# A change to a kernel

A Trainium2 kernel in Tile. Each change is traced through the code before it is run; then its result is given, and at the end why.

## The inputs

From the reference program:

~~~python
D_MODEL = 1024
BATCH = 1
SEQ = 512
DEPTH = 1
HEAD_DIM = 64
MEM_LEN = 256
GRID_W = 64
NA_HEADS = D_MODEL // (2 * HEAD_DIM)
NA_WIN_ROWS = 8
NA_WIN_COLS = 16
DIL_PAIRS = ((128, 1), (512, 4), (2048, 16))
DIL_GROUPS = len(DIL_PAIRS)
DIL_HEADS_PER_GROUP = D_MODEL // (4 * HEAD_DIM)
DIL_HEADS = DIL_GROUPS * DIL_HEADS_PER_GROUP
DIL_BLOCK = 128
MEM_HEADS = 4
T5_BUCKETS = 32
T5_MAX_DIST = 1024
N_GROUPS = 4
EXPERTS_PER_GROUP = 8
N_EXPERTS = N_GROUPS * EXPERTS_PER_GROUP
TOP_K = 2
D_EXPERT = D_MODEL // 2
MOE_BLOCK = 256
EPS = 1e-6
NEG_INF = -1e30
NA_W = NA_HEADS * HEAD_DIM
DIL_W = DIL_HEADS * HEAD_DIM
DIL_OUT_W = DIL_HEADS_PER_GROUP * HEAD_DIM
MEM_W = MEM_HEADS * HEAD_DIM
IN_COLS = 3 * NA_W + 3 * DIL_W + MEM_W
MIX_W = NA_W + DIL_OUT_W + MEM_W
IN_SPLITS = (NA_W, 2 * NA_W, 3 * NA_W, 3 * NA_W + DIL_W, 3 * NA_W + 2 * DIL_W, 3 * NA_W + 3 * DIL_W)
kernel_name = 'hybrid_natten_dilated_memory_hmoe_encoder'
_drawn_inputs = setup_inputs
def setup_inputs(seed: int = 0) -> dict:
    key = jax.random.key(seed)
    ks = jax.random.split(key, 18)
    f32 = jnp.float32
    def nrm(k, shape, sc):
        return jax.random.normal(k, shape, f32) * sc
    L = DEPTH
    return {
        'x': nrm(ks[0], (BATCH, SEQ, D_MODEL), 1.0),
        'mem': nrm(ks[1], (BATCH, MEM_LEN, D_MODEL), 1.0),
        'g_mix': 1.0 + nrm(ks[2], (L, D_MODEL), 0.02),
        'w_in': nrm(ks[3], (L, D_MODEL, IN_COLS), D_MODEL ** -0.5),
        'qk_gain': 1.0 + nrm(ks[4], (L, 3, 2, HEAD_DIM), 0.02),
        'na_rpb': nrm(ks[5], (L, NA_HEADS, 2 * NA_WIN_ROWS - 1, 2 * NA_WIN_COLS - 1), 0.1),
        't5_table': nrm(ks[6], (T5_BUCKETS, DIL_HEADS), 0.1),
        'g_mem': 1.0 + nrm(ks[7], (L, D_MODEL), 0.02),
        'w_mem_kv': nrm(ks[8], (L, D_MODEL, 2 * MEM_W), D_MODEL ** -0.5),
        'w_out': nrm(ks[9], (L, MIX_W, D_MODEL), MIX_W ** -0.5),
        'g_ffn': 1.0 + nrm(ks[10], (L, D_MODEL), 0.02),
        'w_r1': nrm(ks[11], (L, D_MODEL, N_GROUPS), D_MODEL ** -0.5),
        'b_r1': nrm(ks[12], (L, N_GROUPS), 0.01),
        'w_r2': nrm(ks[13], (L, D_MODEL, N_EXPERTS), D_MODEL ** -0.5),
        'b_r2': nrm(ks[14], (L, N_EXPERTS), 0.01),
        'w1': nrm(ks[15], (L, N_EXPERTS, D_MODEL, D_EXPERT), D_MODEL ** -0.5),
        'w3': nrm(ks[16], (L, N_EXPERTS, D_MODEL, D_EXPERT), D_MODEL ** -0.5),
        'w2': nrm(ks[17], (L, N_EXPERTS, D_EXPERT, D_MODEL), D_EXPERT ** -0.5),
    }
def setup_inputs(seed=0):
    import zlib
    import numpy as np
    out = dict(_drawn_inputs(seed))
    spreads = {}
    factors = {'g_mix': 3.76,
     'qk_gain': 4.464,
     'na_rpb': 2.933,
     't5_table': 3.163,
     'g_mem': 8.0,
     'b_r1': 23.648,
     'b_r2': 31.448,
     'g_ffn': 8.0}
    for name, (base, spread) in spreads.items():
        noise = np.random.default_rng([zlib.crc32(name.encode()), seed]).standard_normal(out[name].shape)
        drawn = base * np.exp(spread * noise) if base else spread * noise
        out[name] = jnp.asarray(drawn.astype(out[name].dtype))
    for name, factor in factors.items():
        out[name] = (out[name] * factor).astype(out[name].dtype)
    return out
~~~

## The kernel

This version passes the check below. Parts that the changes do not touch are left out, as marked.

~~~python
import math
from contextlib import ExitStack
import numpy as np
import concourse.bass as bass
import concourse.tile as tile
from concourse import mybir
from concourse.act_sets import SETS
from concourse.masks import make_identity
from concourse._compat import with_exitstack
F32 = mybir.dt.float32
F32R = mybir.dt.float32r
BF16 = mybir.dt.bfloat16
I32 = mybir.dt.int32
U32 = mybir.dt.uint32
AF = mybir.ActivationFunctionType
ALU = mybir.AluOpType
AX = mybir.AxisListType
PS = bass.MemoryType.PSUM
DR = bass.MemoryType.DRAM
P = 128
S = 512
D = 1024
KT = D // P
M = 256
NE = 32
NPAIR = 16
CAP = 64
FAR = 1024
F = 512
EPS = 1e-6
NEG = -1e30
RING = "k2 b q k1 h h g g m m h h d e j k v w".split()
AGAIN = ["k0", "va"] + RING
LN_EXP = [s.name for s in SETS].index("natural_log_exp_and_others")
NA_KEYS = ((64, 248), (0, 248), (0, 248), (0, 192))
NA_COL = (0, 184, 184, 432)
QA, KA, VA, QD, KD, VD, QM = 0, 512, 1024, 1536, 2304, 3072, 3840
@with_exitstack
def tile_encoder(ctx: ExitStack, tc, x, mem, g_mix, g_mem, g_ffk, w_in, w_kv, w_out, gains,
                 na_tab, dil_tab, w_r, b_r, w1, w3, w2, out):
    nc = tc.nc
    V = nc.vector
    cst = ctx.enter_context(tc.tile_pool(name="cst", bufs=1))
    drp = ctx.enter_context(tc.tile_pool(name="drp", bufs=1, space=DR))
    gov = drp.tile([S, NE], F32, name="gov")
    xd = drp.tile([S, D], F32, name="xd")
    man = ExitStack()
    man.enter_context(tc.manual_schedule())
    def xtile(name, n=D):
        return cst.tile([P, 4, n], F32, name=name, tag="x", padded_shape=[P, 4, D])
    rk = ctx.enter_context(tc.tile_pool(name="rk", bufs=1))
    big = ctx.enter_context(tc.tile_pool(name="big", bufs=1))
    BUFS = {"q": 1, "g": 2, "h": 4, "b": 1, "m": 2, "k0": 1, "k1": 1, "k2": 1, "va": 1}
    x_sb = xtile("x_sb")
    gx = cst.tile([P, KT], F32, name="gx")
    gm = cst.tile([P, KT], F32, name="gm")
    gfk = cst.tile([P, 2, KT], F32, name="gfk")
    gn = cst.tile([P, 6], F32, name="gn")
    nc.scalar.add_instruction(mybir.InstLoadActFuncSet(
        name=nc.get_next_instruction_name(), engine=mybir.EngineType.Activation, ins=[], outs=[],
        act_func_set_id=LN_EXP))
    nc.scalar.dma_start(gx, g_mix)
    nc.scalar.dma_start(gn, gains)
    nc.scalar.dma_start(gm, g_mem)
    ident = cst.tile([P, P], F32, name="ident")
    make_identity(nc, ident)
    keep = ExitStack()
    r1 = keep.enter_context(tc.tile_pool(name="r1", bufs=1))
    def granule(kind, name, dt=F32):
        return big.tile([P, 4, 512], dt, name=name, tag=kind, bufs=BUFS[kind])
    att_stack = ExitStack()
    r3 = att_stack.enter_context(tc.tile_pool(name="r3", bufs=1, side="right"))
    for tag, n in (("kvm", 4), ("qTm", 4), ("dtmp", 2), ("vt", 2), ("vt", 2)):
        r3.tile([P, n * 256], F32, name="place", tag=tag, bufs=2 if tag == "vt" else 1)
    r2 = att_stack.enter_context(tc.tile_pool(name="r2", bufs=1, side="right"))
    wr = r2.tile([P, KT, 36], F32, name="wr")
    br = r2.tile([P, 36], F32, name="br")
    ps_stack = ExitStack()
    ps = ps_stack.enter_context(tc.tile_pool(name="ps", bufs=1, space=PS))
    def bank(tag, bufs, name):
        return ps.tile([P, 512], F32, name=name, tag=tag, bufs=bufs)
    NPT = 3
    pts, lgs = [0], set()
    def pt(name):
        pts[0] += 1
        return bank("pt", NPT, name)
    def pt_wait(n=1):
        while pts[0] > NPT - n:
            yield
            yield
    def lg_wait(*js):
        while any(j in lgs for j in js):
            yield
            yield
        lgs.update(js)
    active, soft_q, out_q = [], [], []
    urgency = {}
    def start(q):
        if q and q[0][0]():
            g = q.pop(0)[1]
            active.append(g)
            urgency[g] = 0
    def advance(g):
        try:
            u = next(g)
            urgency[g] = 5 if u is None else u
        except StopIteration:
            active.remove(g)
    def phase():
        for g in sorted(active, key=lambda g: urgency.get(g, 5)):
            advance(g)
    def join(g):
        active.append(g)
        advance(g)
    def step(products=None, before=None):
        pts[0] = 0
        lgs.clear()
        start(out_q)
        start(out_q)
        start(soft_q)
        phase()
        if products:
            products()
        phase()
        if before:
            before()
    def rstd_ops(st):
        return [
            ("V", 0.07, lambda: V.tensor_scalar(st[:, 1], st[:, 0], 1.0 / D, EPS, op0=ALU.mult, op1=ALU.add)),
            ("A", 0.1, lambda: nc.scalar.activation(st[:, 2], st[:, 1], AF.Ln)),
            ("A", 0.1, lambda: nc.scalar.activation(st[:, 2], st[:, 2], AF.Exp, scale=-0.5)),
            ("V", 0.07, lambda: V.tensor_mul(st[:, 3], st[:, 2], st[:, 2])),
            ("V", 0.07, lambda: V.tensor_mul(st[:, 3], st[:, 3], st[:, 1])),
            ("V", 0.07, lambda: V.tensor_scalar(st[:, 3], st[:, 3], -0.5, 1.5, op0=ALU.mult, op1=ALU.add)),
            ("V", 0.07, lambda: V.tensor_mul(st[:, 3], st[:, 3], st[:, 2])),
        ]
    def rstd_end(st):
        for _, _, op in rstd_ops(st):
            op()
        return st[:, 3]
    NW, NG = 7, 18
    first_w = granule("q", "wq", F32R)
    for tag in [f"mix{a}{c}" for a in range(3) for c in "hl"] + [f"w{i}" for i in range(4, 2 * NW)] + ["mix3h", "mix3l"]:
        r1.tile([P, 512], F32R, name="place", tag=tag)
    slots = [2 * NW - (8 * NG + 16) % (2 * NW)]
    def pieces(n):
        def piece():
            i = slots[0] % (2 * NW)
            slots[0] += 1
            t = first_w[:, i] if i < 4 else r1.tile([P, 512], F32R, name="wp", tag=f"w{i}")
            return t.rearrange("p (a b) -> p a b", b=n)
        return [piece(), piece()]
    def halves(src, dst, eng=None):
        nc.scalar.activation(dst[0], src, AF.Copy)
        (eng or nc.gpsimd).tensor_sub(dst[1], src, dst[0])
        return dst
    amid, rows_ready = {}, []
    class Group:
        def __init__(self, src, col, post, order="nat", steps=4, rows=None, dims=False):
            self.src, self.col, self.post, self.order, self.steps, self.dims = src, col, post, order, steps, dims
            self.left, self.rows = steps, hT if rows is None else rows
            self.hi, self.lo = [], []
        @property
        def done(self):
            return self.left == 0
        def load(self, parts=1):
            self.raw = granule("g", "wc").rearrange("p a (b c) -> p (a b) c", c=2 * P)
            src = self.src[:, self.col:self.col + 2 * P].rearrange("(k p) c -> p k c", p=P)
            for i in range(0, KT, KT // parts):
                ks = slice(i, i + KT // parts)
                nc.sync.dma_start(self.raw[:, ks], src[:, ks])
        def split(self, q, eng=None):
            s = self.raw[:, 2 * q:2 * q + 2]
            h, l = halves(s, pieces(2 * P), eng)
            for k in range(2):
                self.hi.append(h[:, k])
                self.lo.append(l[:, k])
        def tokens(self, a):
            if self.order == "rot":
                return [slice(a * P - 64, a * P + 64)] if a else [slice(0, 64), slice(S - 64, S)]
            return [slice(a * P, (a + 1) * P)]
# ... lines 182 to 203 left out
    def by_col(t):
        return t.rearrange("p (c r) -> p r c", r=8)
    def by_row(t):
        return t.rearrange("p (r c) -> p r c", r=8)
    def by_tok(t):
        return t.rearrange("p (s j) -> p s j", j=4)
    def places(dst, src, a, order, rot):
        n = a * P
        if order == "cls":
            return [(dst.rearrange("p (j s) -> p s j", j=4)[:, 32 * a:32 * a + 32], by_tok(src))]
        if order == "col":
            d, s = by_col(dst)[:, 2 * a:2 * a + 2], src.rearrange("p (r c) -> p r c", r=2)
            return [(d[:, :, 8:64], s[:, :, 0:56]), (d[:, :, 0:8], s[:, :, 56:64])] if rot else [(d, s)]
        if not rot:
            return [(dst[:, n:n + P], src)]
        if a == 3:
            return [(dst[:, n + 64:n + P], src[:, 0:64]), (dst[:, 0:64], src[:, 64:P])]
        return [(dst[:, n + 64:n + P + 64], src)]
    def qk_post(g, a, p, gi, order, rot, fac, dst):
# ... lines 223 to 225 left out
        sq = r2.tile([P, 2 * P], F32, name="sq", tag="sq", bufs=1)
        raw = r2.tile([P, 4, 64], F32, name="raw", tag="raw", bufs=4)
        w = r2.tile([P, 3, 4], F32, name="rw", tag="rw", bufs=5)
# ... lines 229 to 255 left out
    def v_post(g, a, p, fac, dst):
        yield
        yield 1
        nc.scalar.activation(dst, p[:, 0:2 * P], AF.Copy, scale=fac(a))
        g.left -= 1
    def v_edge(g, p):
        yield
        yield 1
        nc.scalar.activation(box_v["d"][0:64, 0, 0:256], p[0:64, 0:256], AF.Copy, scale=fac[0:64, 0, 0, 0:1])
        nc.scalar.activation(box_v["e"][0:64], p[0:64, 256:512].rearrange("p (h d) -> p h d", h=2), AF.Copy,
                             scale=fac[0:64, 2, 0, 0:1])
        g.left -= 1
    def v_turn(g, b, p, order, fac, dst):
        yield
        yield 0
        vt = r3.tile([P, S], F32, name="vt", tag="vt", bufs=2)
# ... lines 272 to 288 left out
    def logits(qT, kT, q0, ks):
        lg = [bank(f"lg{j}", 1, f"lg{j}") for j in range(2)]
        for k0, n, c0 in ks:
            for j in range(2):
                nc.tensor.matmul(lg[j][:, c0:c0 + n], qT[j * 64:(j + 1) * 64, q0:q0 + P],
                                 kT[j * 64:(j + 1) * 64, k0:k0 + n], start=True, stop=True)
        return lg
    def softmax(lg, bias, lo, hi, pr, st, fill=True):
# ... lines 297 to 308 left out
    def chunks(hi):
        return [(c, min(P, hi - c)) for c in range(0, hi, P)]
    def transpose_p(pr, cs):
        q = pt("pT")
        for j in range(2):
            for n, (c, w) in enumerate(cs):
                o = (j * len(cs) + n) * P
                nc.tensor.transpose(q[:w, o:o + P], pr[:, j, c:c + w], ident)
        return q
    def evict_p(q, cs):
        m = len(cs)
        sv = r2.tile([P, 4, P], F32, name="pTs", tag="pT", bufs=2)[:, 0:2 * m].rearrange("p (j c) q -> p j c q", c=m)
        qv = q[:, 0:2 * m * P].rearrange("p (j c q) -> p j c q", j=2, c=m)
        if all(w == P for c, w in cs):
            V.tensor_copy(sv, qv)
        else:
            for n, (c, w) in enumerate(cs):
                V.tensor_copy(sv[:w, :, n], qv[:w, :, n])
        return sv
    def pv(acc, sv, v, cs):
        for n, (c, w) in enumerate(cs):
            for j in range(2):
                nc.tensor.matmul(acc[j * 64:(j + 1) * 64, :], v(n, j)[:w, :], sv[:w, j, n, :],
                                 start=(n == 0), stop=(n == len(cs) - 1), skip_group_check=True)
    turn = [0]
    accs = {}
    live = [0]
    def acc_of(g):
        if g not in accs:
            accs[g] = bank("pv", 1, "acc")
        return accs[g]
    def ptile(name):
        live[0] += 1
        return r2.tile([P, 2, 256], F32, name=name, tag="pr", bufs=NPR)
    NPR = 4
    mixh, mixl, mixb = [None] * 8, [None] * 8, {}
    done_last = []
    def mix_tiles(k):
        t = granule("m", "mixm", F32R)
        for i in range(2):
            mixh[k // 2 * 2 + i], mixl[k // 2 * 2 + i] = t[:, 2 * i], t[:, 2 * i + 1]
    def mix_store(k, src, a=None):
        if k < 4:
            if a not in mixb:
                mixb[a] = [r1.tile([P, 4, P], F32R, name="mixb", tag=f"mix{a}{c}") for c in "hl"]
            h, l = [t[:, k] for t in mixb[a]]
        else:
            if mixh[k] is None:
                mix_tiles(k)
            h, l = (mixh[k], mixl[k]) if len(src.shape) == 2 else (by_col(mixh[k]), by_col(mixl[k]))
        nc.scalar.activation(h, src, AF.Copy)
        V.tensor_sub(l, src, h)
    def unit(g, place, a, qT, kT, ks, bias, lo, hi, v, vready, after, last, then=None):
# ... lines 362 to 365 left out
        st = r2.tile([P, 2, 4], F32, name="st", tag="st", bufs=6)
# ... lines 367 to 393 left out
    def dil_unit(hp, g, i, left):
        yield from lg_wait(0, 1)
        if g == 0:
# ... lines 397 to 404 left out
            else:
                if i % 2 == 0:
                    dil["p", i // 2] = r3.tile([P, 2, 2, 256], F32, name="dp0", tag=("qTm", "kvm")[i // 2])
# ... lines 408 to 410 left out
        else:
# ... lines 412 to 418 left out
            pr = r1.tile([P, 2, 2, P], F32, name="dp1", tag=f"mix{2 * hp + i // 2}{'hl'[i % 2]}")
# ... lines 420 to 430 left out
    def dil_merge(hp, box):
        stt = dil[hp, "st"]
        yield
        cl = r2.tile([P, 4, 2, 2, 2], F32, name="cl", tag="nat", bufs=2)
        nat = r2.tile([P, 4, 2, 2, 2], F32, name="nat", tag="nat", bufs=2)
# ... lines 436 to 454 left out
        w = r2.tile([P, 6, 4, 2], F32, name="mrg", tag="mrg", bufs=2)
# ... lines 456 to 469 left out
        al = r2.tile([P, 4, 4], F32, name="al", tag="al", bufs=1)
# ... lines 471 to 486 left out
        acl = r2.tile([P, 4, 2, 2], F32, name="acl", tag="acl", bufs=2)
        V.tensor_copy(acl.rearrange("p j g h -> p (j g h)"), q[:, 0:16])
        box.append((w, acl))
    def dil_pv(hp, g, i, box, turn_of, vready):
# ... lines 491 to 516 left out
            def v(c, j):
                h = h0 + j
                return box_v["e"][:, hp, j * 64:(j + 1) * 64] if i + c == 4 else box_v["d"][:, i + c, h * 64:(h + 1) * 64]
# ... lines 520 to 527 left out
        if i == 3 and g == 1:
            tmp = r3.tile([P, 512], F32, name="dtmp", tag="dtmp", bufs=1)
# ... lines 530 to 540 left out
    def qk_tile(base, key):
        kind = (base in (QA, KA), key)
        if kind not in qk_pairs:
            qk_pairs[kind] = granule(f"k{key}", "qk")
        i = 2 * (base in (KA, KD))
        return qk_pairs[kind][:, i:i + 2]
    hTg = {c: [granule("h", f"hT{c}{j}", F32R) for j in range(2)] for c in "hl"}
    hT = {c: [g[:, k, :] for g in hTg[c] for k in range(4)] for c in "hl"}
    mT2 = {c: [r1.tile([P, 2, M], F32R, name=f"mT{c}{q}", tag=f"mix{q}{c}") for q in range(4)] for c in "hl"}
    mT = {c: [mT2[c][k // 2][:, k % 2, :] for k in range(KT)] for c in "hl"}
    fac = cst.tile([P, 5, 2, 4], F32, name="fac")
    box_v = {}
    def facs(kind):
        return [lambda a, i=i: fac[:, kind, i, a:a + 1] for i in range(2)]
    def qk(base, gi, order, rot, dd, key):
        def post(g, a, p):
            if key not in dd:
                dd[key] = qk_tile(base, key)
                if base == QA:
                    na_prefetch(0)
                    na_prefetch(1)
            return qk_post(g, a, p, gi, order, rot, facs(0), dd[key])
        return Group(w_in, base + key * 256, post)
    mm = {}
    def mem_k(g, a, p):
        if "kv" not in mm:
            mm["kv"] = r3.tile([P, 2, 2, M], F32, name="kvm", tag="kvm")
        return qk_post(g, a, p, 5, "nat", False, facs(4), mm["kv"][:, 0])
    def mem_v(g, a, p):
        return v_post(g, a, p, facs(4)[0], mm["kv"][:, 1, a])
    def mem_q(g, a, p):
        if "q" not in mm:
            mm["q"] = r3.tile([P, 2, S], F32, name="qTm", tag="qTm")
        return qk_post(g, a, p, 4, "col", False, facs(0), mm["q"])
    def dil_v(w):
        def post(g, a, p):
            if "d" not in box_v:
                t = xtile("vd")
                box_v["d"], box_v["row"], box_v["e"] = t[:, :, 0:768], t[:, :, 768:768 + P], t[:, 0:2, 768 + P:D]
            if w == 0 and a == 0:
                return v_edge(g, p)
            if w:
                return v_turn(g, a, p, "cls", fac[:, 1, 0], box_v["d"][:, :, 256 * w + a * P:256 * w + (a + 1) * P])
            return v_post(g, a, p, facs(2)[0], box_v["d"][:, a, 0:256])
        return Group(w_in, VD + 256 * w, post, "nat" if w else "rot", dims=w > 0)
    def na_v(n):
        def post(g, b, p):
            if "a" not in box_v:
                box_v["a"] = granule("va", "va")
            return v_turn(g, b, p, "col", fac[:, 3, 0], box_v["a"][:, :, (2 * n + b) * P:(2 * n + b + 1) * P])
        return Group(w_in, VA + 256 * n, post, dims=True)
# ... lines 592 to 602 left out
    def room():
        return live[0] < NPR
# ... lines 605 to 607 left out
    def dil_logits(hp, g):
        for i in range(4):
            soft_q.append((lambda: gk[2 * g].done and (g == 1 or hp == 0 or turn[0] > TM[1]), dil_unit(hp, g, i, left[hp])))
    def mem_unit(hp, a):
        yield from unit(TM[hp], a, a, mm["q"][:, hp], mm["kv"][:, 0, hp], [(0, M, 0)], None, 0, M,
                        lambda c, j: mm["kv"][:, 1, c, (2 * hp + j) * 64:(2 * hp + j + 1) * 64], lambda: vm.done,
                        lambda acc, place: mix_store(6 + hp, acc) if a == 3 else None, a == 3)
    for hp in range(2):
        dil[hp, "st"] = r2.tile([P, 4, 3, 2, 4], F32, name="dst", tag="dst", bufs=2)
# ... lines 617 to 630 left out
    def na_prefetch(n):
        if n < len(na_order) and n not in nab:
            hp, a = na_order[n]
            lo, hi = NA_KEYS[a]
            if not nab:
                box_v["b"] = rk.tile([P, 2, 2, 256], F32, name="nab", tag="G")
            nab[n] = box_v["b"][:, n % 2]
            nc.scalar.dma_start(nab[n][:, :, 0:hi - lo],
                                na_tab[2 * hp:2 * hp + 2, :, NA_COL[a]:NA_COL[a] + hi - lo].rearrange("h p c -> p h c"))
    def na_unit(n, hp, a):
        lo, hi = NA_KEYS[a]
        ks = [(384, 128, 0), (0, 64, 128)] if a == 3 else [(128 * a + lo, hi - lo, lo)]
        def after(acc, place):
            mix_store(hp, acc[:, place], a)
            if hp == 3:
                done_last.append(a)
        yield from unit(TA[hp], a if hp < 2 else a % 2 * 2 + hp - 2, a, qTa[hp // 2][:, hp % 2], kTa[hp // 2][:, hp % 2], ks,
                        lambda j: nab[n][:, j], lo, hi,
                        lambda c, j: box_v["a"][:, (a + c) % 4, (2 * hp + j) * 64:(2 * hp + j + 1) * 64], lambda: av[hp // 2].done,
                        after, a == 3 and hp != 2, lambda: na_prefetch(n + 2))
    for n, (hp, a) in enumerate(na_order):
        soft_q.append((lambda hp=hp: ak[hp // 2].done and room(), na_unit(n, hp, a)))
    st = r2.tile([P, 4, 4], F32, name="rst", tag="rst", bufs=2)
    def rows_turn(a):
        q = [bank(f"lg{j}", 1, "rT") if a % 2 else pt("rT") for j in range(2)]
        for k in range(KT):
            nc.tensor.transpose(q[k // 4][:, k % 4 * P:(k % 4 + 1) * P], x_sb[:, a, k * P:(k + 1) * P], ident)
        return q
    def rows_split(a, q, *others):
        others = list(others) + [lambda: None] * 4
        ts = []
        for j in range(2):
            t = r2.tile([P, 2, 256], F32, name="rt", tag="pr", bufs=NPR).rearrange("p a (b c) -> p (a b) c", c=P)
# ... lines 664 to 673 left out
    def rows_squares(a):
        junk = r2.tile([P, D], BF16, name="junk", tag="pT", bufs=2)
        if a >= 2:
            V.tensor_tensor_reduce(junk, x_sb[:, a], x_sb[:, a], 1.0, 0.0, ALU.mult, ALU.add, st[:, 0, a:a + 1])
        else:
            nc.scalar.activation(junk, x_sb[:, a], AF.Square, accum_out=st[:, 0, a:a + 1])
    rdr = drp.tile([S], F32, name="rdr")
    def fac_now():
        V.tensor_copy(fac[:, 0, 0], rstd_end(st))
        factor(0)
        rows_ready.append(True)
# ... lines 685 to 708 left out
    def factor(n):
        V.scalar_tensor_tensor(fac[:, n, 1], fac[:, n, 0], 1.0 / 64, fac[:, n, 0], op0=ALU.mult, op1=ALU.mult)
    mem_sb = granule("m", "mem_sb")
    ms = [[mem_sb[:, 2 * a + f] for f in range(2)] for a in range(2)]
    def mem_rows():
# ... lines 714 to 717 left out
        sm = r2.tile([P, 4, 4], F32, name="rst", tag="rst", bufs=2)
        for a in range(2):
            for f in range(2):
                junk = r2.tile([P, 512], BF16, name="junk", tag="pT", bufs=2)
# ... lines 722 to 738 left out
                V.scalar_tensor_tensor(fac[:, 4, 1, 0:2], fac[:, 4, 0, 0:2], 1.0 / 64, fac[:, 4, 0, 0:2], op0=ALU.mult, op1=ALU.mult)
    def consts_late():
        yield
        nc.scalar.dma_start(wr, w_r.rearrange("(k p) c -> p k c", p=P))
        nc.scalar.dma_start(br, bass.AP(tensor=b_r.tensor, offset=b_r.offset, ap=[[0, P], [1, 36]]))
        nc.scalar.dma_start(gfk, g_ffk)
        yield
        yield
        yield
        yield
        V.tensor_tensor(wr, wr, gfk[:, 1].unsqueeze(2).to_broadcast([P, KT, 36]), op=ALU.mult)
    def load_x(*rows, n=1):
        for a in rows:
            for c in range(0, D, D // n):
                nc.sync.dma_start(x_sb[:, a, c:c + D // n], x[a * P:(a + 1) * P, c:c + D // n])
    q = pt("warm")
    for k in range(14):
        nc.tensor.transpose(q[:, k % 4 * P:(k % 4 + 1) * P], ident, ident)
    load_x(0, n=2)
    groups[0].load(4)
    load_x(1, 2, 3)
    groups[1].load()
    for a in range(2):
        for f in range(2):
            nc.sync.dma_start(ms[a][f], mem[a * P:(a + 1) * P, f * 512:(f + 1) * 512])
    for h in range(4):
        nc.sync.dma_start(dt[:, h], dil_tab[h])
    q = rows_turn(0)
    groups[0].split(0)
    def split_rest():
        groups[0].split(2, V)
        groups[0].split(3)
    rows_split(0, q, lambda: groups[0].split(1), *([lambda: None] * 2), split_rest)
    def rows_next():
        rows_split(1, rows_turn(1))
        for g in range(3):
            V.tensor_scalar_mul(gn[:, 2 * g:2 * g + 1], gn[:, 2 * g:2 * g + 1], 0.125)
    for a in range(2):
        rows_squares(a)
    amid[0, 2] = rows_next
    active += [rows_late(), mem_rows()]
    wo_raw, wo_parts, wo_big = {}, {}, {}
    def load_wo(n, hk):
        t = granule("g", "wo")
        nc.sync.dma_start(t, w_out[hk * 512:(hk + 1) * 512, n * 512:(n + 1) * 512].rearrange("(k p) c -> p k c", p=P))
        wo_raw[n, hk] = t
    turns = [(pr, w) for pr in range(NPAIR) for w in range(3)]
    turns[-4], turns[-3] = turns[-3], turns[-4]
    order = [(pr, w, q, h) for pr, w in turns for q in range(2) for h in range(2)]
    order[2:6] = order[4:6] + order[2:4]
    wt, rings, loaded = {}, {}, [0]
    def rows_of(t):
        return t.rearrange("p (a b) c -> p a (b c)", b=2)
    def w2_rows(e):
        return w2[e].rearrange("(p k) c -> p k c", k=4)
    def load_w(count=1):
        for _ in range(count):
            n = loaded[0]
            if n >= len(order):
                return
            loaded[0] += 1
            pr, w, q, h = order[n]
            e = pr + 16 * h
            kind = RING[n] if n < len(RING) else AGAIN[(n - len(RING)) % len(AGAIN)]
            if kind in BUFS:
                t = granule(kind, f"w{w}_{e}_{q}")
            else:
                t = rings[kind].tile([P, 4, 512], F32, name=f"w{w}_{e}_{q}", tag="ring" + kind, bufs=RING.count(kind))
            wt[pr, w, q, h] = t
            if w == 1 and pr == NPAIR - 1 and q == 1:
                for k in (0, 2) if h else ():
                    for i in range(2):
                        nc.sync.dma_start(wt[pr, w, q, i][:, k:k + 2], w3[pr + 16 * i].rearrange("(p k) c -> p k c", k=KT)[:, 4 + k:6 + k, :])
            elif w < 2:
                nc.sync.dma_start(t, (w1, w3)[w][e].rearrange("(p k) c -> p k c", k=KT)[:, 4 * q:4 * q + 4, :])
            elif pr < NPAIR - 1:
                nc.sync.dma_start(rows_of(t), w2_rows(e)[:, 2 * q:2 * q + 2, :])
            elif n < len(order) - 2:
                nc.sync.dma_start(t, w2_rows(e)[:, :, q * 512:(q + 1) * 512])
            elif n == len(order) - 1:
                for f, c in ((slice(0, 4), 0), (slice(0, 2), 256), (slice(2, 4), 256)):
                    for i in range(2):
                        nc.sync.dma_start(wt[pr, w, q, i][:, f, c:c + 256], w2_rows(pr + 16 * i)[:, f, 512 + c:512 + c + 256])
    def wo_split(n, k):
        if n == 0:
            dst = [t[:, 0] for t in pieces(512)]
        else:
            t = wo_big[k // 2]
            dst = t[:, k % 2, :], t[:, 2 + k % 2, :]
        wo_parts[n, k] = halves(wo_raw[n, k // 4][:, k % 4, :], dst)
    loads = [g.load for g in groups[2:]] + [lambda n=n, hk=hk: load_wo(n, hk) for n, hk in ((0, 1), (1, 1), (0, 0))]
    loads.pop(0)()
    for n, g in enumerate(groups):
        for a in range(g.steps):
            def products():
                post = g.products(a)
                if post:
                    active.append(post)
            def before():
                qs = range(a * 4 // g.steps, (a + 1) * 4 // g.steps)
                if n == 0:
                    qs = ((), (0,), (1, 2), (3,))[a]
                for q in qs:
                    if g is groups[-1]:
                        wo_split(0, 4 + q)
                    else:
                        groups[n + 1].split(q)
                if a == g.steps - 1:
                    loads.pop(0)()
                if n == 5 and a == 0:
                    active.append(consts_late())
            step(products, before)
    for k in (2, 3, 0, 1):
        wo_big[k] = granule("h", "wob", F32R)
    def x_rows(dram, a, n=D):
        return bass.AP(tensor=dram.tensor, offset=dram.offset + 16 * a * D, ap=[[D, 16], [64 * D, 8], [1, n]])
    def until(ready):
        n = 0
        while not ready():
            step()
            n += 1
            assert n < 100
    until(lambda: turn[0] > T0[1])
    x1 = xtile("x1")
    for a in range(4):
        nc.scalar.dma_start(x1[:, a], x_rows(x, a))
    def small(name, shape, dt=F32):
        return rk.tile(shape, dt, name=name)
# ... lines 867 to 874 left out
    lg = r2.tile([P, 4, 36], F32, name="lgt")
    O = small("O", [P, 2, 4, NE], BF16)
# ... lines 877 to 882 left out
    at = small("at", [P, 4])
# ... lines 884 to 893 left out
    def G_tile():
        return rk.tile([P, 4, P], F32, name="G", tag="G", padded_shape=[P, 8, P])
    xr, xr2, Gs, first_x = [], [], [], []
    class Task:
        def __init__(self, eng, dur, fn, deps):
            self.block = block[0]
            self.eng, self.dur, self.fn, self.deps, self.users = eng, dur, fn, [d for d in deps if d], []
            for d in self.deps:
                d.users.append(self)
            self.start, self.way = None, None
    tasks, block = [], [0]
    def task(eng, dur, fn, *deps):
        tasks.append(Task(eng, dur, fn, deps))
        return tasks[-1]
    def run_tasks():
        LAT = {"P": 0.15, "V": 0.13, "A": 0.2, "G": 0.15}
        def way(t):
            if t.way is None:
                t.way = t.dur + max([way(u) + (LAT[t.eng] if u.eng == t.eng != "P" else 0.2 if u.eng != t.eng else 0) for u in t.users], default=0)
            return t.way
# ... lines 914 to 932 left out
    NF = 3
    FIRST, LISTED = wop_order[:NF], wop_order[NF:]
    LEAD = 1.0
    def route():
        x_done, sq_done, lgt_done, free_lg, tb_done, pt_free, rl_done, mb_done, wop_prev, f_done = {}, {}, {}, {}, {}, [], {}, {}, [], {}
        parts, last_p, x_got = {}, [], {}
        def add_x(a, n, p):
            sl = x1[:, a, n * 512:(n + 1) * 512]
            V.tensor_add(sl, sl, p)
        def square(a, n):
            junk = r3.tile([P, 512], BF16, name="junk", tag="dtmp", bufs=1)
            nc.scalar.activation(junk, x1[:, a, n * 512:(n + 1) * 512], AF.Square, accum_out=sqs[:, a, n:n + 1])
        def rows(a):
            st = {}
            def turn_x(n):
                st["q", n] = bank("pt", NPT, "tTp")
                for k in range(4):
                    c = n * 512 + k * P
                    nc.tensor.transpose(st["q", n][:, k * P:(k + 1) * P], x1[:, a, c:c + P], ident)
            def copy(n):
                if "tT" not in st:
                    st["tT"] = r3.tile([P, 2, 512], F32, name="tT", tag=("qTm", "kvm")[a % 2])
                nc.scalar.activation(st["tT"][:, n], st["q", n], AF.Copy)
            def logits_x(n):
                if n == 1:
                    st["l"] = bank(f"lg{a % 2}", 1, "rl")
                for k in range(4):
                    nc.tensor.matmul(st["l"][:, 0:36], st["tT"][:, n, k * P:(k + 1) * P], wr[:, 4 * n + k, :],
                                     start=(n == 1 and k == 0), stop=(n == 0 and k == 3))
            rl = None
            for n in (1, 0):
                t = task("P", 0.46, lambda n=n: turn_x(n), x_done.get((a, n)), *pt_free[-NPT:][:1] if len(pt_free) >= NPT else ())
                c = task("A", 0.57, lambda n=n: copy(n), t, rl_done.get(a - 2))
                pt_free.append(c)
# ... lines 967 to 975 left out
            def full():
                if a % 2 == 0:
                    xr2.append(granule(("k0", "va")[a // 2], "xr"))
                xr.append(xr2[a // 2][:, 2 * (a % 2):2 * (a % 2) + 2].rearrange("p a b -> p (a b)"))
                nc.scalar.activation(xr[a], x1[:, a], AF.Copy, scale=r)
            def store():
                nc.scalar.dma_start(xd[a * P:(a + 1) * P], xr[a])
# ... lines 983 to 985 left out
        def choose(a, lgt):
            st, used = {}, [0]
            def temp(*shape):
                n = used[0]
                used[0] += math.prod(shape)
                s = slice(n, used[0])
                return lambda: st["scr"][:, s].rearrange("p (k e) -> p k e", k=shape[0]) if len(shape) == 2 else st["scr"][:, s]
            d4, bias, ge, mm, d, fm, ps_, ix = temp(4), temp(4), temp(4), temp(16), temp(NE), temp(NE), temp(2), temp(2)
            C, Cg, best, where = temp(2, 16), temp(2, 16), temp(8), temp(8)
            G4, FL, o, g = lg[:, a, 0:4], lg[:, a, 4:36], O[:, :, a], gt[:, :, a]
            def m(i):
                return mm()[:, i:i + 1]
            def v(dur, fn, *deps):
                return task("V", dur, fn, *deps)
            def first():
                st["scr"] = r2.tile([P, 4, 64], F32, name="scr", tag="raw", bufs=4).rearrange("p h d -> p (h d)")
                V.tensor_reduce(m(0), G4, axis=AX.X, op=ALU.max)
# ... lines 1003 to 1012 left out
            def rank_mm():
                st["q"] = bank(f"lg{a % 2}", 1, "rk")[:, 0:NE]
                nc.tensor.matmul(st["q"], ones, half, start=True, stop=False)
                for b in range(a):
                    nc.tensor.matmul(st["q"], ones, mb[:, b], start=False, stop=False)
                for k in range(2):
                    nc.tensor.matmul(st["q"], upper, o[:, k], start=False, stop=(k == 1))
# ... lines 1020 to 1023 left out
            def slots():
                if not Gs:
                    Gs.append(G_tile())
                V.tensor_scalar(Gs[0][:, a], places_, at[:, a:a + 1], None, op0=ALU.is_equal)
# ... lines 1028 to 1036 left out
            def e(dur, fn, *deps):
                return task(eng, dur * slow, fn, *deps)
            c_ = e(0.1, lambda: E.tensor_add(C(), o[:, :, 0:16], o[:, :, 16:32]), o0, o1)
            def v0():
                t = (r3, r2)[a // 2].tile([P, S], F32R, name="val", tag=("vt", "pT")[a // 2], bufs=2)
                st["A"], st["v"] = t[:, 0:256].rearrange("p (k s) -> p k s", k=2), t[:, 256:352].rearrange("p (k v e) -> p k v e", k=2, v=3)
                E.tensor_scalar(st["v"][:, :, 0], C(), pos1[:, a:a + 1], None, op0=ALU.mult)
# ... lines 1044 to 1051 left out
            A_ = [e(0.24, lambda k=k: E.tensor_scalar(st["A"][:, k], places_, ps_()[:, k:k + 1], None, op0=ALU.is_equal), t[k], v_) for k in range(2)]
            def first_gather():
                if a == 0:
                    first_x.append(bank("pj", 2, "xq"))
                for k in range(4):
                    nc.tensor.matmul(first_x[0][:, k * P:(k + 1) * P], xr[a][:, k::KT], Gs[0][:, a],
                                     start=(a == 0 and k == 0), stop=(a == 3), skip_group_check=True)
            x_got[a] = task("P", 0.9, first_gather, G_last[-1], f_done[a], x_got.get(a - 1), last_p[0], x_done[LISTED[-2]])
            def table():
                if a == 0:
                    tb[0] = bank("pv", 1, "tb")
                for k in range(2):
                    nc.tensor.matmul(tb[0][:, 0:48], st["A"][:, k], st["v"][:, k].rearrange("p v e -> p (v e)"),
                                     start=(a == 0 and k == 0), stop=(a == 3 and k == 1))
            tb_done[a] = task("P", 0.1, table, A_[1], A_[0], v2, tb_done.get(a - 1))
        for a, n in LISTED:
            block[0] = a
            def mm(a=a, n=n):
                wo_products(a, n, (0, 1, 2, 3))
                parts[a, n] = pos[n]
            p = task("P", 2.75, mm, *wop_prev[-2:-1], *last_p)
            last_p[:] = [p]
            x_done[a, n] = task("V", 0.67, lambda a=a, n=n: add_x(a, n, parts[a, n]), p)
            wop_prev.append(x_done[a, n])
            sq_done[a, n] = task("A", 0.8, lambda a=a, n=n: square(a, n), x_done[a, n])
        G_last = []
        for a in range(4):
            block[0] = a
            rows(a)
        task("P", 3.0, lambda: None, x_got[3])
        run_tasks()
    ON_DVE = (3,)
    tab = small("tab", [P, 32])
    slot = small("slot", [P, 4, 16])
    gate = small("gate", [P, 16])
    tb = [None]
    def wo_post(a, n, p, last):
        yield 6
        sl = x1[:, a, n * 512:(n + 1) * 512]
        V.tensor_add(sl, sl, p)
        if last:
            junk = r3.tile([P, 512], BF16, name="junk", tag="dtmp", bufs=1)
            nc.scalar.activation(junk, sl, AF.Square, accum_out=sqs[:, a, n:n + 1])
    pos = {}
    def wo_products(a, n, ks):
        p = pos[n] = bank("pj", 2, "wop")
        for k in ks:
            h, l = wo_parts[n, k]
            mh, ml = [t[:, k] for t in mixb[a]] if k < 4 else (mixh[k][:, a * P:(a + 1) * P], mixl[k][:, a * P:(a + 1) * P])
            nc.tensor.matmul(p, mh, h, start=(k == ks[0]), stop=False)
            nc.tensor.matmul(p, mh, l, start=False, stop=False)
            nc.tensor.matmul(p, ml, h, start=False, stop=(k == ks[-1]))
    def ready(ks):
        return lambda: all(mixh[k] for k in ks)
    for n in range(2):
        for a in range(4):
            def products():
                wo_products(a, n, (4, 5, 6, 7))
                join(wo_post(a, n, pos[n], False))
            def before():
                for w, k in (((1, 4 + a),), ((0, a), (1, a)))[n]:
                    wo_split(w, k)
                if a == 3 and n == 0:
                    load_wo(1, 0)
                if a == 2 and n == 1:
                    load_w(4)
                if a == 3 and n == 1:
                    load_w(4)
            until(ready((4, 5, 6, 7)))
            step(products, before)
    for a, n in FIRST:
        def products():
            wo_products(a, n, (0, 1, 2, 3))
            join(wo_post(a, n, pos[n], True))
        until(lambda: a in done_last)
        step(products)
    until(lambda: not active)
    assert not soft_q and not out_q
    route()
    load_w(2)
    keep.close()
    moe = ExitStack()
    ring_ = moe.enter_context(tc.tile_pool(name="ringd", bufs=1, reuse_waits="tile"))
    for kind in "dejk":
        rings[kind] = ring_
        ring_.tile([P, 4, 512], F32, name="place", tag="ring" + kind)
    load_w(4)
    att_stack.close()
    wk_ = moe.enter_context(tc.tile_pool(name="wk", bufs=1, side="right", reuse_waits="tile"))
    rings["v"] = rings["w"] = wk_
    for tag, n, bufs in (("rows", 4, 2), ("xT", 2, 4), ("u", 2, 1), ("uT", 2, 1), ("ringw", 8, 1), ("ringv", 8, 1)):
        for _ in range(bufs):
            wk_.tile([P, n * 256], F32, name="place", tag=tag, bufs=bufs)
    def scale_x(q, half):
        xT = wk_.tile([P, 4, P], F32, name="xT", tag="xT", bufs=4)
        V.tensor_tensor(xT, q, gfk[:, 0, 4 * half:4 * half + 4].unsqueeze(2).to_broadcast([P, 4, P]), op=ALU.mult)
        return xT
    xT = [scale_x(first_x[0].rearrange("p (k s) -> p k s", k=4), 0)]
    none = small("none", [P, 16])
    V.tensor_scalar(none, tb[0][:, 0:16], 0.0, 4096.0, op0=ALU.is_equal, op1=ALU.mult)
    V.scalar_tensor_tensor(none, tb[0][:, 0:16], -1.0, none, op0=ALU.add, op1=ALU.add)
    where_ = small("where", [P, 16], U32)
    V.tensor_copy(where_, none)
    rows_in = [wk_.tile([P, D], F32, name="rows", tag="rows", bufs=2) for _ in range(2)]
    for t in rows_in:
        nc.gpsimd.memset(t, 0.0)
    def rows_load(pr):
        if pr < NPAIR:
            nc.gpsimd.indirect_dma_start(out=rows_in[pr % 2], out_offset=None, in_=xd,
                                         in_offset=bass.IndirectOffsetOnAxis(ap=where_[:, pr:pr + 1], axis=0),
                                         bounds_check=S - 1, oob_is_err=False)
    for pr in (1, 2):
        rows_load(pr)
    for a in range(4):
        V.tensor_scalar(slot[:, a], tb[0][:, 0:16], float(a * P), None, op0=ALU.subtract)
    V.tensor_copy(tab, tb[0][:, 16:48])
    V.tensor_add(gate, tab[:, 0:16], tab[:, 16:32])
    ps_stack.close()
    ps2 = moe.enter_context(tc.tile_pool(name="ps2", bufs=1, space=PS, reuse_waits="tile"))
    def trp(name):
        return ps2.tile([P, 4, P], F32, name=name, tag="ct", bufs=5)
    def one_hot(pr):
        ot = wk_.tile([P, 4, P], F32R, name="ot", tag="ot", bufs=2)
        V.tensor_tensor(ot, iota.unsqueeze(1).to_broadcast([P, 4, P]), slot[:, :, pr:pr + 1].to_broadcast([P, 4, P]), op=ALU.is_equal)
        return ot
    def gather_first():
        q = trp("xTp")
        for k in range(4, KT):
            for a in range(4):
                nc.tensor.matmul(q[:, k - 4], xr[a][:, k::KT], Gs[0][:, a], start=(k == 4 and a == 0), stop=(a == 3), skip_group_check=True)
        return scale_x(q, 1)
    def turn_rows(pr):
        nxt = []
        for half in range(2):
            q = trp("xTp")
            for k in range(4):
                nc.tensor.transpose(q[:, k], rows_in[pr % 2][:, 4 * half + k::KT], ident)
            nxt.append(scale_x(q, half))
        rows_load(pr + 2)
        return nxt
    def up_tile(w):
        return ps2.tile([P, F], F32, name=f"h{w}", tag="hy", bufs=3)
    def up_half(pr, w, q, p):
        for k in range(4 * q, 4 * q + 4):
            for h in range(2):
                nc.tensor.matmul(p[h * 64:(h + 1) * 64, :], xT[k // 4][:, k % 4, h * 64:(h + 1) * 64], wt[pr, w, q, h][:, k % 4, :],
                                 start=(k == 0), stop=(k == KT - 1), skip_group_check=True)
            if k % 4 == 3:
                load_w(2)
    def up(pr, w):
        p = up_tile(w)
        for q in range(2):
            up_half(pr, w, q, p)
        return p
    def combine(pr, c0, n, ot, yh, yl):
        def chunks():
            for a in range(4):
                c = ps2.tile([P, 512], F32, name="c", tag="ct", bufs=5)
                nc.tensor.matmul(c, ot[:, a], yh, start=True, stop=False)
                nc.tensor.matmul(c, ot[:, a], yl, start=False, stop=True)
                sl = x1[:, a, c0:c0 + n]
                V.tensor_add(sl, sl, c)
        return chunks
    ovi = small("ovi", [1, 1], I32)
    ovp = small("ovp", [P, 1])
    def leftover():
        wkb = wk_.tile([P, 2, 4, NE], F32, name="wkb", tag="uT", bufs=1, padded_shape=[P, 4, 4, NE])
        for h in range(2):
            V.tensor_scalar(rank[:, :, 16 * h:16 * h + 16], rank[:, :, 16 * h:16 * h + 16], float(CAP + h * FAR), None, op0=ALU.is_gt)
        V.tensor_mul(wkb, O, rank.unsqueeze(1).to_broadcast([P, 2, 4, NE]))
        V.tensor_mul(wkb, wkb, gt.unsqueeze(3).to_broadcast([P, 2, 4, NE]))
        V.tensor_mul(rank, rank, mb)
        V.tensor_add(wkb[:, 0], wkb[:, 0], wkb[:, 1])
        nc.scalar.dma_start(gov.rearrange("(a p) e -> p a e", p=P), wkb[:, 0])
        V.tensor_reduce(ovp, rank.rearrange("p a e -> p (a e)"), axis=AX.X, op=ALU.add)
    def count():
        q = ps2.tile([P, 512], F32, name="ovq", tag="ct", bufs=5)
        nc.tensor.matmul(q[0:1, 0:1], ovp, onef, start=True, stop=True)
        V.tensor_copy(ovi, q[0:1, 0:1])
    load_w(2)
    between = []
    p_first = []
    def gate_half(pr):
# ... lines 1235 to 1243 left out
        u = wk_.tile([P, F], F32, name="u", tag="u", bufs=1)
        nc.scalar.activation(u, p1, AF.Silu)
        return u
    def hidden(pr, u):
# ... lines 1248 to 1259 left out
        uT = wk_.tile([P, 4, P], F32, name="uT", tag="uT", bufs=1)
# ... lines 1261 to 1264 left out
    def expert_out(pr, uT):
        ot = one_hot(pr)
        ys = [ps2.tile([P, 512], F32, name="y", tag="hy", bufs=3) for _ in range(2)]
        for q in range(2):
            for n, y in enumerate(ys):
# ... lines 1270 to 1274 left out
                if q:
                    yh, yl = [wk_.tile([P, 512], F32R, name="y" + c, tag="y" + c, bufs=2) for c in "hl"]
                    nc.scalar.activation(yh, y, AF.Copy, scale=gate[:, pr:pr + 1])
                    V.scalar_tensor_tensor(yl, y, gate[:, pr:pr + 1], yh, op0=ALU.mult, op1=ALU.subtract)
                    between.append(combine(pr, n * 512, 512, ot, yh, yl))
            load_w(2)
    def last_out(pr, uT):
        ot = one_hot(pr)
        yt, y2 = {}, {}
        def products(c0, n, fs):
            if c0 not in yt:
                yt[c0] = ps2.tile([P, 512], F32, name="y", tag="hy", bufs=3)[:, 0:n]
            for f in fs:
                for h in range(2):
                    nc.tensor.matmul(yt[c0][h * 64:(h + 1) * 64, :], uT[:, f, h * 64:(h + 1) * 64],
                                     wt[pr, 2, c0 // 512, h][:, f, c0 % 512:c0 % 512 + n],
                                     start=(f == 0), stop=(f == 3), skip_group_check=True)
        def gated(c0, n):
            yh, yl = [wk_.tile([P, 512], F32R, name="y" + c, tag="xT" if c0 else "y" + c, bufs=4 if c0 else 2)[:, 0:n] for c in "hl"]
            nc.scalar.activation(yh, yt[c0], AF.Copy, scale=gate[:, pr:pr + 1])
            V.scalar_tensor_tensor(yl, yt[c0], gate[:, pr:pr + 1], yh, op0=ALU.mult, op1=ALU.subtract)
            y2[c0] = yh, yl
        def spread_out(c, c0, n, a):
            for k, y in enumerate(y2[c0]):
                nc.tensor.matmul(c, ot[:, a], y, start=(k == 0 and c0 != 768), stop=(k == 1), skip_group_check=True)
        def store(c, c0, a):
            sl = x1[:, a, c0:c0 + 512]
            V.tensor_add(sl, sl, c)
            (nc.sync, nc.scalar)[a % 2 if c0 else 0].dma_start(x_rows(out[:, c0:c0 + 512], a, 512), sl)
        def first(*blocks):
            for a in blocks:
                c = ps2.tile([P, 512], F32, name="c", tag="ct", bufs=5)
                spread_out(c, 0, 512, a)
                store(c, 0, a)
# ... lines 1309 to 1317 left out
        cs = [ps2.tile([P, 512], F32, name="c", tag="ct", bufs=5) for a in range(4)]
# ... lines 1319 to 1336 left out
    with tc.If(flag > 0):
        with tc.tile_pool(name="ov", bufs=1) as ov, tc.tile_pool(name="ovps", bufs=1, space=PS) as ovs:
            with tc.For_i(0, NE) as e:
                ws = []
                for w, (src, kk) in enumerate(((w1, KT), (w3, KT), (w2, 4))):
                    t = ov.tile([P, kk, KT * 512 // kk], F32, name=f"ow{w}")
# ... lines 1343 to 1345 left out
                for a in range(4):
                    gv = ov.tile([P, 1], F32, name="gv")
                    nc.sync.dma_start(gv, gov[a * P:(a + 1) * P, bass.ds(e, 1)])
                    t = ov.tile([P, D], F32, name="ovt")
                    nc.sync.dma_start(t, xd[a * P:(a + 1) * P])
                    o = ov.tile([P, D], F32, name="ovo")
                    nc.sync.dma_start(o, x_rows(out, a))
                    tT = ov.tile([P, KT, P], F32, name="ovtT")
                    for k in range(KT):
                        q = ovs.tile([P, P], F32, name="ovq1")
# ... lines 1356 to 1358 left out
                    for w in range(2):
                        p = ovs.tile([P, F], F32, name=f"ovh{w}")
# ... lines 1361 to 1363 left out
                    u = ov.tile([P, F], F32, name="ovu")
                    nc.scalar.activation(u, hp[0], AF.Silu)
                    V.tensor_mul(u, u, hp[1])
                    uT = ov.tile([P, 4, P], F32, name="ovuT")
                    for f in range(4):
                        q = ovs.tile([P, P], F32, name="ovq1")
                        nc.tensor.transpose(q, u[:, f * P:(f + 1) * P], ident)
                        V.tensor_copy(uT[:, f], q)
                    for n in range(2):
                        y = ovs.tile([P, 512], F32, name="ovy")
# ... lines 1374 to 1378 left out
def _tables(na_rpb, t5_table):
# ... lines 1380 to 1384 left out
    for a, kc0, nk in ((0, 0, 23), (1, 8, 31), (3, 40, 24)):
# ... lines 1386 to 1388 left out
        kr = np.tile(np.arange(8), nk)
# ... lines 1390 to 1393 left out
    def bucket(rel):
        n = np.abs(rel)
        nf = np.maximum(n, 1).astype(np.float32)
        large = 8 + (np.log(nf / np.float32(8)) / np.float32(math.log(128.0)) * np.float32(8)).astype(np.int32)
        return (rel > 0) * 16 + np.where(n < 8, n, np.minimum(large, 15))
# ... lines 1399 to 1421 left out
def kernel(**inputs):
# ... lines 1423 to 1428 left out
    for name, v in lay.items():
        arrays[f"in_{name}_dram"] = v
        args.append(nc.dram_tensor(f"in_{name}_dram", v.shape, mybir.dt.from_np(v.dtype), kind="ExternalInput").ap())
    args.append(nc.dram_tensor("out_0_dram", (S, D), F32, kind="ExternalOutput").ap())
# ... lines 1433 to 1437 left out
~~~

## The check

Each version is built for the chip and then run in the instruction-level simulator with its race detector on. The run must end, and the outputs must be finite and agree with the reference within bounds. A version can fail by a data race, a semaphore race, a deadlock, NaN or inf, wrong values, a read of memory that it has not written, or a refusal by the build. The simulator fills memory that was never written with NaN and refuses most reads of bytes that still belong to an earlier tile. Tile gives a tile its slot at its first write; tiles of one tag take their slots in the order in which the code first writes them, while other ready work may be reordered; a deadlock over slots is found when the kernel is built.

## Change 1, to the kernel above

~~~diff
--- before.py
+++ after.py
@@ -29,8 +29,7 @@
 F = 512
 EPS = 1e-6
 NEG = -1e30
-RING = "k2 b q k1 h h g g m m h h d e j k v w".split()
-AGAIN = ["k0", "va"] + RING
+RING = "k2 b q k1 k0 h h g g va m m h h d e j k v w".split()
 LN_EXP = [s.name for s in SETS].index("natural_log_exp_and_others")
 NA_KEYS = ((64, 248), (0, 248), (0, 248), (0, 192))
 NA_COL = (0, 184, 184, 432)
@@ -799,7 +798,7 @@
             loaded[0] += 1
             pr, w, q, h = order[n]
             e = pr + 16 * h
-            kind = RING[n] if n < len(RING) else AGAIN[(n - len(RING)) % len(AGAIN)]
+            kind = RING[n % len(RING)]
             if kind in BUFS:
                 t = granule(kind, f"w{w}_{e}_{q}")
             else:
@@ -1114,7 +1113,7 @@
                 if a == 3 and n == 0:
                     load_wo(1, 0)
                 if a == 2 and n == 1:
-                    load_w(4)
+                    load_w(5)
                 if a == 3 and n == 1:
                     load_w(4)
             until(ready((4, 5, 6, 7)))
@@ -1128,7 +1127,7 @@
     until(lambda: not active)
     assert not soft_q and not out_q
     route()
-    load_w(2)
+    load_w(3)
     keep.close()
     moe = ExitStack()
     ring_ = moe.enter_context(tc.tile_pool(name="ringd", bufs=1, reuse_waits="tile"))
~~~

### Trace

1. Hunks in order.
 - Hunk 1: `RING` gains `k0` at index 4 and `va` at index 9. It had 18 entries and now has 20. `AGAIN` is removed.
 - Hunk 2: the kind of load n becomes `RING[n % len(RING)]`. This decides which tag (k0, va, h, g, m and so on) each weight tile takes.
 - Hunk 3: `load_w(4)` becomes `load_w(5)` at n == 1, a == 2 of the first wo loops.
 - Hunk 4: `load_w(2)` becomes `load_w(3)` after `route()`.

2. Old schedule by hand. The calls are 4, 4 and 2, then 4 after `keep.close()`.
 - Loads 0–3 take k2, b, q, k1; 4–7 take h, h, g, g; 8–9 take m, m; 10–13 take h, h, d, e.
 - `load_w(2)` before `between` then takes j and k (14, 15); v and w follow inside `up_half`.
 - Load 18 is the first to take `AGAIN[0]` = k0, and load 19 takes va. Both are issued from `up_half`, well after `route()`.

3. New schedule by hand.
 - Loads 0–4 take k2, b, q, k1, k0; 5–8 take h, h, g, g.
 - After `route()`, 9–11 take va, m, m; then 12–15 take h, h, d, e; then 16–17 take j, k; 18–19 take v, w.
 - Load 20 wraps to k2, as old load 20 did (`AGAIN[2]`). From load 20 on, the old and new kinds are equal: old (n − 18) % 20 into k0, va, k2… at n = 20 gives k2, and at n = 38 gives k0. New n = 38 gives index 18 = v, so the equality fails at 38. That correction only concerns the order within a cycle: both cycles hold the same 20 places.

4. Do the calls still line up with pool openings? Tags d and e need `rings["d"]`, which is set after `keep.close()`. Up to `keep.close()`, 5 + 4 + 3 = 12 loads are made, indices 0–11, all in `BUFS`. Load 14 (d) falls in the `load_w(4)` after `rings[kind] = ring_`. Tags v and w first come after `rings["v"] = rings["w"] = wk_`. No missing key.

5. Do the h loads overtake `wo_big`? Loads 5 and 6 are the h tiles, issued in `before()` at a == 3, n == 1. The rotation gives them the slots of `wo_big[2]` and `wo_big[3]`, the first two made. Those hold k = 4..7 of n = 1, whose last products are `wo_products(3, 1, (4, 5, 6, 7))`, issued earlier in that step. The slots are freed by earlier instructions; this closes.

6. Who else uses tag k0? `BUFS` gives `"k0": 1`. Its tiles in code order are: the qk tiles from `qk_tile`; then, new, load 4, at n == 1, a == 2 of the wo loops; then, inside `route()`, `xr2.append(granule(("k0", "va")[a // 2], "xr"))` for a = 0. Before the change the weight on k0 came after xr; now it comes before it.

7. What must happen before xr gets the slot? With one buffer, the first write of xr, `nc.scalar.activation(xr[a], x1[:, a], AF.Copy, scale=r)`, needs load 4's tile released, so all of that tile's readers must finish. `order[2:6] = order[4:6] + order[2:4]` makes index 4 equal (0, 0, 1, 0). Its reader is `up_half(0, 0, 1, p)`, through `wt[pr, w, q, h][:, k % 4, :]` for k = 4..7.

8. Can those readers run without xr? They multiply `xT[k // 4]`, that is `xT[1]` for k = 4..7. The first half comes from `first_x[0]`, written by `first_gather` from `xr[a][:, k::KT]`; `gather_first` forms the other half, also from `xr[a]`. Some of the calling lines in `gate_half` are left out, but every matmul of `up` is defined and issued after `route()`, whose `first_gather` reads xr on the same TensorE. The Trainium skill states that matmuls start and complete in program order, and under `manual_schedule` that is the order of the code, so the `up` matmuls sit behind `first_gather` in any case.

9. The cycle is then: the xr write on ScalarE waits for release of wt[0, 0, 1, 0]; that release waits for pair 0's `up` matmuls; those wait for `first_gather`, which waits for the xr write. The kernel is under `manual_schedule`, and tiles of one tag are first written in code order, so no reordering puts xr ahead of load 4.

10. The va place: load 9 is made after `route()`, so it follows xr for a = 2, 3. Its DMA on the sync queue waits for `gather_first`. The xd store is on `nc.scalar`, and `rows_load` is on gpsimd, so nothing printed that feeds `gather_first` is queued behind it. That place closes.

11. Weighing: the tag k0 order, weight before xr with one slot, is a circular wait on every schedule, and it does not depend on data. No earlier fault shows. The forecast is a deadlock over the k0 slot, most likely reported when the kernel is built.

Verdict before the run: it deadlocks (chance of passing: 3 in 100).

### Result

The version deadlocked.

~~~text
DeadlockException: Deadlock detected!
Tile xr_4623 (needed by I-4624, InstActivation from kernel.py::979) is waiting for a slot of tag 'k0' of pool 'big' (bufs=1); all of that tag's slots are held by w0_0_1_4427.
If the tiles on a line above must be live at the same time, raise bufs= for their tag or give some of them another tag.
  line 1432, in kernel: with _tile.TileContext(nc) as tc:
~~~

## Trying a fix

Steps 6 to 9 already found this fault: xr_4623, first written by I-4624 (InstActivation), waits for tag k0 of pool big, bufs=1, held by w0_0_1_4427, which is load 4, pair 0, expert 0, q=1. The repair here puts k0 after xr and keeps load five, then an h, behind wo_products(3, 1).

~~~diff
--- before.py
+++ after.py
@@ -30,5 +30,5 @@
 EPS = 1e-6
 NEG = -1e30
-RING = "k2 b q k1 k0 h h g g va m m h h d e j k v w".split()
+RING = "k2 b q k1 h h g g m m h h d e j k v w k0 va".split()
 LN_EXP = [s.name for s in SETS].index("natural_log_exp_and_others")
 NA_KEYS = ((64, 248), (0, 248), (0, 248), (0, 192))
@@ -1114,5 +1114,5 @@
                     load_wo(1, 0)
                 if a == 2 and n == 1:
-                    load_w(5)
+                    load_w(4)
                 if a == 3 and n == 1:
                     load_w(4)
@@ -1128,5 +1128,5 @@
     assert not soft_q and not out_q
     route()
-    load_w(3)
+    load_w(4)
     keep.close()
     moe = ExitStack()
~~~

One ring of 20 remains. Loads 0 to 7 precede route() and use neither k0 nor va; those come at 18 and 19, inside up_half, after xr. The counts 4, 4, 4, 4, 2 keep the changed lead of 18 tiles. After j halves the newest load reuses index 2j - 3, already read. The risk is the earlier j, k, v and w loads and the left-out place of gather_first; k0 may wait for it, but no earlier matmul needs k0. A pass is likely. Chance of passing: 88 in 100.

The patched version passed the check.

The pass shows that both `k0` and `va` loads may follow `route()`; no hunk was tested alone, and the patched version was not run on a chip. It cures the cycle, restores the kernel's original sequence of kinds and gives up the early `k0` place, but keeps one list and the 18 loads. Counted from 0, as elsewhere here, "load five, then an h" is one off: once `k0` leaves, `load_w(5)` would move load 4, an h, ahead of `wo_products(3, 1, (4, 5, 6, 7))`. Whether that would fail was not tested. The order of the halves, and so the reuse count, rests partly on `gate_half`, whose lines are left out.

## Why change 1 failed

The deciding rule is stated with the check: tiles of one tag are first written in code order. With `"k0": 1`, a weight requested before xr must lose all its readers before xr is written, and those readers need `xT`, which is made from xr.

Before the change, `AGAIN[0]` first put a weight on `k0` at load 18. `load_w` reached that load only after `route()` had asked for xr.

On a chip. The build stops while the instructions are being ordered, so no program exists and nothing reaches a chip.

The trace in hindsight. The forecast was right, and by the true cause. Steps 6 to 9 decided it.

Step 3 is false where it says "From load 20 on, the old and new kinds are equal" and treats load 38 as the first break. The kinds do differ at 38, but not there first. Of loads 20 to 39 they agree only at 20 to 23 (k2, b, q, k1), 25 (h) and 27 (g). They first differ at load 24, where the old rule gives `AGAIN[6]`, which is h, and the new one gives `RING[4]`, which is k0. The slip does not touch the finding.

Steps 2 and 8 lean partly on `gate_half`, which is left out. The results settle the doubt over the `k0` order. They say nothing directly of step 10's `va` at load 9, since the patched version moves that place to load 19.

To carry over. When a prefetch is moved onto a one-buffer tag, list that tag's tiles in code order and check that no tile still to be written there feeds the readers of the prefetched one.
